# A change to a kernel

A Trainium2 kernel in Tile. Each change is traced through the code before it is run; then its result is given, and at the end why.

## The inputs

From the reference program:

~~~python
D_MODEL = 1024
BATCH = 1
SEQ = 512
DEPTH = 2
GRID_W = 64
CTX_LEN = 256
NORM_EPS = 1e-6
HEAD_DIM = 64
DIFF_HEADS = 4
DIFF_VDIM = 2 * HEAD_DIM
DIFF_WIDTH = DIFF_HEADS * DIFF_VDIM
DIFF_PROJ = 3 * DIFF_WIDTH
DIFF_SUBLN_EPS = 1e-5
Q_BLOCK = 128
ROPE_BASE = 10000.0
ROPE_AXIS_DIM = HEAD_DIM // 2
RWKV_HEADS = 8
RWKV_WIDTH = RWKV_HEADS * HEAD_DIM
DECAY_LORA = 64
ICLR_LORA = 64
GATE_LORA = 128
RWKV_PROJ = 3 * RWKV_WIDTH + DECAY_LORA + ICLR_LORA + GATE_LORA
RWKV_SPLITS = (RWKV_WIDTH, 2 * RWKV_WIDTH, 3 * RWKV_WIDTH, 3 * RWKV_WIDTH + DECAY_LORA, 3 * RWKV_WIDTH + DECAY_LORA + ICLR_LORA)
RWKV_GN_EPS = 64e-5
EVEN_PROJ = DIFF_PROJ + RWKV_PROJ
MIX_WIDTH = DIFF_WIDTH + RWKV_WIDTH
SSM_INNER = 2 * D_MODEL
SSM_HEAD_DIM = 64
SSM_HEADS = SSM_INNER // SSM_HEAD_DIM
SSM_GROUPS = 4
SSM_HEADS_PER_GROUP = SSM_HEADS // SSM_GROUPS
SSM_STATE = 128
SSM_CONV = 5
SSM_CHUNK = 128
SSM_CONV_CH = SSM_INNER + 2 * SSM_GROUPS * SSM_STATE
SSM_NORM_EPS = 1e-5
~~~

The reference program's inputs, by name, type and shape:

~~~text
x: float32 [1, 512, 1024]
c: float32 [1, 1024]
ctx: float32 [1, 256, 1024]
c_ctx: float32 [1024]
ada_w: float32 [2, 1024, 6144]
ada_b: float32 [2, 6144]
norm_mix: float32 [2, 1024]
norm_ffn: float32 [2, 1024]
ev_w_in: float32 [1, 1024, 3328]
ev_w_out: float32 [1, 1024, 1024]
diff_lambda: float32 [1, 4, 64]
diff_subln: float32 [1, 128]
rwkv_mu: float32 [1, 2, 1792]
rwkv_w0: float32 [1, 2, 512]
rwkv_w_up: float32 [1, 2, 64, 512]
rwkv_a0: float32 [1, 2, 512]
rwkv_a_up: float32 [1, 2, 64, 512]
rwkv_g_up: float32 [1, 128, 512]
rwkv_k_k: float32 [1, 512]
rwkv_k_a: float32 [1, 512]
rwkv_r_k: float32 [1, 8, 64]
rwkv_ln_w: float32 [1, 512]
rwkv_ln_b: float32 [1, 512]
ssm_w_in: float32 [1, 1024, 5184]
ssm_conv_w: float32 [1, 5, 3072]
ssm_conv_b: float32 [1, 3072]
ssm_dt_bias: float32 [1, 2, 32]
ssm_a_log: float32 [1, 2, 32]
ssm_d: float32 [1, 32]
ssm_norm_w: float32 [1, 2048]
ssm_w_out: float32 [1, 2048, 1024]
ffn_w_up: float32 [2, 1024, 5632]
ffn_conv_w: float32 [2, 3, 2816]
ffn_conv_b: float32 [2, 2816]
ffn_w_down: float32 [2, 2816, 1024]
final_norm: float32 [1024]
~~~

## The kernel

This version passes the check below. Parts that the changes do not touch are left out, as marked.

~~~python
import math
from contextlib import ExitStack
import numpy as np
import concourse.bass as bass
from concourse import mybir
F32 = mybir.dt.float32
F32R = mybir.dt.float32r
AF = mybir.ActivationFunctionType
ALU = mybir.AluOpType
AX = mybir.AxisListType
PSUM = bass.MemoryType.PSUM
DRAM = bass.MemoryType.DRAM
D = 1024
KD = 8
NCTX = 256
NLAT = 512
T = 768
EVEN = 3328
SSM_IN = 5184
HID = 2816
NH = 22
EPS = 1e-6
CDEC = math.exp(-0.5)
def param_layout():
    cols = {}
    n = 0
    for name, w in (
        ("ada_b", 96), ("norm_mix", 16), ("norm_ffn", 16), ("final_norm", 8),
        ("mu", 28), ("w0", 8), ("a0", 8), ("k_k", 4), ("k_a", 4), ("r_k", 4), ("ln_w", 4), ("ln_b", 4),
        ("subln", 1), ("lamv", 256), ("conv_w", 120), ("conv_b", 24), ("norm_w", 16), ("ffn_cw", 132),
        ("ffn_cb", 44), ("dt_bias", 1), ("a_log", 1), ("d", 16),
    ):
        cols[name] = (n, w)
        n += w
    return cols, n
PCOLS, NPAR = param_layout()
def const_layout():
    cols = {}
    n = 0
    for name, w in (("ident", 128), ("bd", 128), ("mask", 128), ("triu", 128), ("tril", 128), ("rc", 512), ("rs", 512)):
        cols[name] = (n, w)
        n += w
    return cols, n
CCOLS, NCST = const_layout()
# ... lines 45 to 47 left out
    def put(name, v):
        o, w = CCOLS[name]
        c[:, o:o + w] = v
# ... lines 51 to 66 left out
def host_layout(inp):
    f = {k: np.asarray(v) for k, v in inp.items()}
    par = np.zeros((128, NPAR), np.float32)
    def put(name, v):
        o, w = PCOLS[name]
        par[:, o:o + w] = v
    def cols(v):
        return np.ascontiguousarray(v).reshape(-1, 128).T
# ... lines 75 to 83 left out
    put("dt_bias", np.tile(f["ssm_dt_bias"].reshape(64), 2)[:, None])
    put("a_log", np.tile(f["ssm_a_log"].reshape(64), 2)[:, None])
# ... lines 86 to 97 left out
SEG_ALL = ((1, 0, NCTX), (0, NCTX, T))
SEG_LAT = ((0, 0, NLAT),)
def build(tc, a, out, dump=None, stop=None):
    nc = tc.nc
    V, S, G, PE, SY = nc.vector, nc.scalar, nc.gpsimd, nc.tensor, nc.sync
    if dump is None:
        def dump(name, ap):
            return None
    def act(o, i, func, bias=0.0, scale=1.0, **kw):
        S.activation(out=o, in_=i, func=func, bias=bias, scale=scale, **kw)
    def tt(o, x, y, op):
        V.tensor_tensor(out=o, in0=x, in1=y, op=op)
    def ts(o, x, s1, op0, s2=None, op1=None):
        if op1 is None:
            V.tensor_scalar(out=o, in0=x, scalar1=s1, scalar2=None, op0=op0)
        else:
            V.tensor_scalar(out=o, in0=x, scalar1=s1, scalar2=s2, op0=op0, op1=op1)
    def stt(o, x, s, y, op0, op1):
        V.scalar_tensor_tensor(out=o, in0=x, scalar=s, in1=y, op0=op0, op1=op1)
    def split(hi, lo, src):
        act(hi, src, AF.Copy)
        tt(lo, src, hi.bitcast(F32), ALU.subtract)
    HALF = ((0, slice(0, 64), slice(64, 128)), (1, slice(64, 128), slice(0, 64)))
    MUL, ADD, SUB, MAX, MIN = ALU.mult, ALU.add, ALU.subtract, ALU.max, ALU.min
    with ExitStack() as es:
        cp = es.enter_context(tc.tile_pool(name="cp", bufs=1))
        wp = es.enter_context(tc.tile_pool(name="wp", bufs=3))
        pd = None
        wsp = None
        dr = es.enter_context(tc.tile_pool(name="dr", bufs=1, space=DRAM))
        par = cp.tile([128, NPAR], F32, name="par")
        cst = cp.tile([128, NCST - 1024], F32, name="cst")
        SY.dma_start(out=par, in_=a["par"])
        SY.dma_start(out=cst, in_=a["cst"][:, 0:NCST - 1024])
        def P(name, i=0, n=1):
            o, w = PCOLS[name]
            return par[:, o + i:o + i + n]
        def C(name):
            o, w = CCOLS[name]
            return cst[:, o:o + w]
        ident = C("ident")
        bd = C("bd")
        small = cp.tile([128, 16], F32, name="small")
        V.memset(small[:, 0:1], 1.0)
        ones = small[:, 0:1]
        mod = cp.tile([128, 2, 48, 2], F32, name="mod")
        am = cp.tile([128, 2, 2, 8, 2], F32, name="am")
        cs = cp.tile([128, KD, 32], F32, name="cs")
        V.memset(cs, 0.0)
        ct = cp.tile([128, KD, 2], F32, name="ct")
        SY.dma_start(out=ct, in_=a["cT"])
        act(cs[:, :, 0:2], ct, AF.Silu)
        def wload(src, k, m):
            w = wp.tile([128, 8, 128], F32, tag="ws", name="ws")
            SY.dma_start(out=w[:, 0:k, 0:m], in_=src.rearrange("(k p) m -> p k m", p=128))
            return w[:, 0:k, 0:m]
        def wsplit(src, k):
            w = wload(src, k, 128)
            hi = wsp.tile([128, 8, 128], F32R, tag="wh", name="wh")[:, 0:k, :]
            lo = wsp.tile([128, 8, 128], F32R, tag="wl", name="wl")[:, 0:k, :]
            split(hi, lo, w)
            return hi, lo
        def mm3(ps, whl, xhl, k0, nk, segs, first=True, last=True, xk0=0):
            wh, wl = whl
            xh, xl = xhl
            for k in range(nk):
                for j, (w, x) in enumerate(((wh, xh), (wh, xl), (wl, xh))):
                    for po, lo, hi in segs:
                        PE.matmul(ps[:, po:po + hi - lo], lhsT=w[:, k0 + k, :], rhs=x[:, xk0 + k, lo:hi],
                                  start=(first and k == 0 and j == 0), stop=(last and k == nk - 1 and j == 2))
        DSEG = ((256, 0, NCTX), (512, NCTX, T))
        LSEG = ((512, 0, NLAT),)
        LSEG_OFF = ((512, NCTX, T),)
        def dense_ps():
            return pd.tile([128, 1024], F32, tag="d", name="dps")
        def ada(layer, blocks, pool, tag="t", bufs=1):
            for b0 in range(blocks[0], blocks[1], 4):
                ps = pool.tile([128, 512], F32, tag=tag, name="adaps", bufs=bufs)
                for g in range(4):
                    b = b0 + g
                    w = wload(a["ada_w"][layer][:, b * 128:(b + 1) * 128], KD, 128)
                    for k in range(KD):
                        PE.matmul(ps[32 * g:32 * g + 32, 0:128], lhsT=cs[:, k, :], rhs=w[:, k, :],
                                  start=(k == 0), stop=(k == KD - 1))
                ev = wp.tile([128, 128], F32, tag="adaev", name="adaev", bufs=2)
                act(ev, ps[:, 0:128], AF.Copy)
                PE.transpose(ps[:, 128:256], ev, ident)
                tt(mod[:, layer, b0:b0 + 4, :],
                   ps[:, 128:256].rearrange("p (g c) -> p g c", g=4)[:, :, 0:2],
                   P("ada_b", layer * 48 + b0, 4).unsqueeze(2).to_broadcast([128, 4, 2]), ADD)
        def prep_am(layer, which, pname):
            stt(am[:, layer, which], mod[:, layer, 8 + 24 * which:16 + 24 * which, :], 1.0,
                P(pname, layer * 8, 8).unsqueeze(2).to_broadcast([128, 8, 2]), ADD, MUL)
        def rsqrt_small(v, n):
            w = wp.tile([128, 4, 48], F32, tag="rsq", name="rsq", bufs=2)
            r, t = w[:, 0, 0:n], w[:, 1, 0:n]
            act(r, v, AF.Sqrt)
            V.reciprocal(out=r, in_=r)
            tt(t, r, r, MUL)
            tt(t, t, v, MUL)
            ts(t, t, -0.5, MUL, 1.5, ADD)
            tt(r, r, t, MUL)
            return r
        def bcast_rows(ps, off, r, nt):
            for i in range(nt):
                PE.matmul(ps[:, off + i * 128:off + (i + 1) * 128], lhsT=r[:, i:i + 1].to_broadcast([128, 128]),
                          rhs=ident, start=True, stop=True)
        def bcast_heads(ps, off, r, nt):
            for i in range(nt):
                for e in range(2):
                    PE.matmul(ps[64 * e:64 * e + 64, off + i * 128:off + (i + 1) * 128],
                              lhsT=r[:, 2 * i + e:2 * i + e + 1].to_broadcast([128, 64]), rhs=ident, start=True, stop=True)
        def norm_rows(x, sqf, n, nk, col, scale, eps, ps=None):
# ... lines 211 to 219 left out
            v = wp.tile([128, 48], F32, tag="rsv", name="rsv", bufs=2)[:, 0:nt]
# ... lines 221 to 224 left out
        def norm_mod(pool, x, h, layer, which, segs, n):
            rs = norm_rows(lambda k: x[:, k, :], lambda k: pool.tile([128, n], F32, tag="sq", name="sq", bufs=2),
                           n, KD, ones, 1.0 / D, EPS)
            hh, hl = h
            for k in range(KD):
                t = pool.tile([128, n], F32, tag="nt", name="nt", bufs=2)
                tt(t, x[:, k, :], rs, MUL)
                for c, lo, hi in segs:
                    act(t[:, lo:hi], t[:, lo:hi], AF.Identity, bias=mod[:, layer, 24 * which + k, c:c + 1],
                        scale=am[:, layer, which, k, c:c + 1])
                split(hh[:, k, :], hl[:, k, :], t)
        xspill = dr.tile([128, KD, T], F32, name="xspill")
        projd = dr.tile([4, 128, 4, T], F32, name="projd")
        attd = dr.tile([128, 4, T], F32, name="attd")
        rwd = dr.tile([128, 4, T], F32, name="rwd")
        with ExitStack() as e0:
            pr0 = e0.enter_context(tc.tile_pool(name="pr0", bufs=1))
            wa = pr0.tile([128, T], F32, name="wa")
            gs = pr0.tile([128, T], F32, name="gs")
            with ExitStack() as e1:
                pd = e1.enter_context(tc.tile_pool(name="pd", bufs=2, space=PSUM))
                wsp = e1.enter_context(tc.tile_pool(name="wsp", bufs=2))
                p0 = e1.enter_context(tc.tile_pool(name="p0", bufs=1))
                pp = e1.enter_context(tc.tile_pool(name="pp", bufs=2, space=PSUM))
                hh = p0.tile([128, KD, T], F32R, name="hh")
                hl = p0.tile([128, KD, T], F32R, name="hl")
                with tc.tile_pool(name="px", bufs=1) as px:
                    x = px.tile([128, KD, T], F32, name="x")
# ... lines 253 to 262 left out
                p0 = e1.enter_context(tc.tile_pool(name="p0b", bufs=1))
                rot = p0.tile([128, 1024], F32, name="rot")
                SY.dma_start(out=rot, in_=a["cst"][:, NCST - 1024:NCST])
                NS = ((256, 0, 512), (512, 0, 256))
                lam = p0.tile([128, 8], F32, name="lam")
                lv = p0.tile([128, 2, 64], F32, name="lv")
# ... lines 269 to 276 left out
                subw = p0.tile([128, 1], F32, name="subw")
                ts(subw, P("subln"), 1.0 - lam_init, MUL)
                def proj0(m, base):
                    ps = dense_ps()
                    w = wsplit(a["ev_w_in"][:, base + m * 128:base + (m + 1) * 128], KD)
                    mm3(ps, w, hs, 0, KD, DSEG)
                    return ps
                def rope(ps, nm):
                    o = p0.tile([128, T], F32, tag=nm, name=nm, bufs=2)
                    act(o[:, 0:NCTX], ps[:, 256:512], AF.Copy)
                    sh = p0.tile([128, NLAT], F32, tag="rsh", name="rsh", bufs=1)
                    V.stream_shuffle(sh, ps[:, 512:1024], [(i + 16) % 32 for i in range(32)])
                    tt(o[:, NCTX:T], ps[:, 512:1024], rot[:, 0:512], MUL)
                    tt(sh, sh, rot[:, 512:1024], MUL)
                    tt(o[:, NCTX:T], o[:, NCTX:T], sh, ADD)
                    return o
                def tr_evac(src_cols, hi, lo):
                    n = len(src_cols)
                    ps = pp.tile([128, 512], F32, tag="t", name="tps", bufs=1)
                    for i, sc in enumerate(src_cols):
                        PE.transpose(ps[:, i * 128:(i + 1) * 128], sc, ident)
                    v = ps[:, 0:n * 128].rearrange("p (n c) -> p n c", c=128)
                    split(hi, lo, v)
                def stack_q(qT):
                    qs = [p0.tile([128, T], F32R, tag="qs%d" % m, name="qs") for m in range(2)]
                    for m, own, oth in HALF:
                        act(qs[m][own], qT[own], AF.Copy)
                        tt(qs[m][oth], qT[own], qs[m][own].bitcast(F32), SUB)
                    return qs
                def stack_k(kT):
                    ka = [p0.tile([128, T], F32R, tag="ka%d" % m, name="ka") for m in range(2)]
                    kl = [p0.tile([128, T], F32R, tag="kl%d" % m, name="kl") for m in range(2)]
                    for m, own, oth in HALF:
                        act(ka[m][own], kT[own], AF.Copy)
                        act(ka[m][oth], kT[own], AF.Copy)
                        tt(kl[m][own], kT[own], ka[m][own].bitcast(F32), SUB)
                        act(kl[m][oth], kl[m][own].bitcast(F32), AF.Copy)
                    return ka, kl
                def softmax_units(qs, ks, q0, nq, nk, vbase, aTh, aTl):
                    ka, kl = ks
                    st = p0.tile([128, 8], F32, tag="st", name="st", bufs=2)
                    pr = p0.tile([128, 2, T], F32, tag="pr", name="pr", bufs=1)
                    s = pp.tile([128, 1536], F32, tag="s", name="s", bufs=1)
# ... lines 320 to 335 left out
                    aa = p0.tile([128, T], F32, tag="aa", name="aa", bufs=2)
# ... lines 337 to 342 left out
                def attention(h, qs, ks, vT):
                    ot = p0.tile([128, T], F32, tag="ot", name="ot", bufs=2)
                    vh = p0.tile([128, 6, 128], F32R, tag="vh", name="vh", bufs=1)
                    vl = p0.tile([128, 6, 128], F32R, tag="vl", name="vl", bufs=1)
                    for k0, k1 in ((0, 4), (4, 6)):
                        tr_evac([vT[:, kk * 128:(kk + 1) * 128] for kk in range(k0, k1)], vh[:, k0:k1, :], vl[:, k0:k1, :])
                    for q0, nqt, nk, o0 in ((0, 2, 256, 0), (256, 4, T, 256)):
                        aTh = p0.tile([128, 6, 512], F32R, tag="aTh", name="aTh", bufs=1)
                        aTl = p0.tile([128, 6, 512], F32R, tag="aTl", name="aTl", bufs=1)
                        for qq in range(nqt):
                            softmax_units(qs, ks, q0 + qq * 128, qq, nk, 0, aTh, aTl)
                        po = pp.tile([128, 512], F32, tag="t", name="tps", bufs=1)
# ... lines 355 to 360 left out
                    rs = norm_rows(lambda k: ot, lambda k: p0.tile([128, T], F32, tag="sqa", name="sqa", bufs=1),
                                   T, 1, ones, 1.0 / 128, 1e-5, ps=pp.tile([128, 1536], F32, tag="s", name="s", bufs=1)[:, 0:1024])
                    stt(ot, ot, subw, rs, MUL, MUL)
                    SY.dma_start(out=attd[:, h, :], in_=ot)
                for h in range(4):
                    ps = proj0(8 + h, 0)
                    vT = p0.tile([128, T], F32, tag="vT", name="vT", bufs=1)
# ... lines 368 to 374 left out
                muc = p0.tile([128, 14], F32, name="muc")
                tt(muc, P("mu", 0, 14), P("mu", 14, 14), ADD)
                ts(muc, muc, -1.0, MUL, 1.0, ADD)
                def tshift(j):
                    ps = proj0(j, 1536)
                    o = p0.tile([128, T], F32, tag="tsh", name="tsh", bufs=3)
                    act(o, ps[:, 256:1024], AF.Copy, scale=muc[:, j:j + 1])
                    for lo, hi in ((0, NCTX), (NCTX, T)):
                        stt(o[:, lo + 1:hi], ps[:, 256 + lo:256 + hi - 1], P("mu", j), o[:, lo + 1:hi], MUL, ADD)
                        stt(o[:, lo:hi - 1], ps[:, 256 + lo + 1:256 + hi], P("mu", 14 + j), o[:, lo:hi - 1], MUL, ADD)
                    return o
# ... lines 386 to 392 left out
                for j in (4, 5, 6, 7, 0, 1, 2, 3, 8, 9, 10, 11):
# ... lines 394 to 396 left out
                    if q == 1:
                        kr = p0.tile([128, T], F32, tag="kr", name="kr", bufs=4)
                        act(kr, o, AF.Copy, scale=P("k_k", j % 4))
                        krs.append(kr)
                    if j == 7:
                        ps = pp.tile([128, 1536], F32, tag="s", name="s", bufs=1)
                        for m, kr in enumerate(krs):
                            sq = p0.tile([128, T], F32, tag="sqa", name="sqa", bufs=1)
# ... lines 405 to 408 left out
                        v = wp.tile([128, 48], F32, tag="rsv", name="rsv", bufs=2)
                        ts(v, ps[:, 0:48], 1e-12, MAX)
                        r = rsqrt_small(v, 48)
                        for m, kr in enumerate(krs):
                            ps = pp.tile([128, 1536], F32, tag="s", name="s", bufs=1)
# ... lines 414 to 419 left out
            with ExitStack() as e2:
                pw = e2.enter_context(tc.tile_pool(name="pw", bufs=1))
                pq = e2.enter_context(tc.tile_pool(name="pq", bufs=2, space=PSUM))
                lora = pw.tile([128, 2, 512], F32, name="lora")
                SY.dma_start(out=lora, in_=a["lora"])
                gup = pw.tile([128, 512], F32, name="gup")
                SY.dma_start(out=gup, in_=a["g_up"])
                hb = pw.tile([128, 24], F32, name="hb")
# ... lines 428 to 431 left out
                bdr = pw.tile([128, 4, 128], F32, name="bdr")
                bdm = pw.tile([128, 128], F32, name="bdm")
# ... lines 434 to 436 left out
                rmask = pw.tile([128, 1024], F32, name="rmask")
                V.memset(rmask, 1.0)
                V.memset(rmask.rearrange("p (c t) -> p c t", t=64)[:, :, 0:1], 0.0)
                mask = C("mask")
                def load_slice(q, t0, nm):
                    t = pw.tile([128, 4, 256], F32, tag=nm, name=nm, bufs=1)
                    SY.dma_start(out=t, in_=projd[q, :, :, t0:t0 + 256])
                    return t
# ... lines 445 to 447 left out
                for gi in range(3):
                    chunks = {}
                    mt = pw.tile([128, 32, 64], F32, tag="mt", name="mt", bufs=1)
                    for d in range(2):
                        t0 = (gi * 256, (0, 512, 256)[gi])[d]
                        rs_, ks_, kks_ = (load_slice(q, t0, nm) for q, nm in ((0, "slr"), (1, "slk"), (3, "slkk")))
# ... lines 454 to 459 left out
                        sg = pw.tile([128, 4, 256], F32, tag="sg", name="sg", bufs=1)
                        ta = pw.tile([128, 4, 256], F32, tag="ta", name="ta", bufs=1)
                        for m2 in range(2):
                            zp = pq.tile([128, 2, 256], F32, tag="za", name="za")
                            ap_ = pq.tile([128, 2, 256], F32, tag="za", name="za")
# ... lines 465 to 476 left out
                        V.tensor_tensor_scan(out=sgf, data0=rmask, data1=sgf, initial=0.0, op0=MUL, op1=ADD)
                        wx = pw.tile([128, 4, 4, 65], F32, tag="wx", name="wx", bufs=1)
                        V.memset(wx[:, :, :, 0:1], 1.0)
                        act(wx[:, :, :, 1:65], sg.rearrange("p m (c t) -> p m c t", t=64), AF.Exp, scale=-CDEC)
                        act(sg, sg, AF.Exp, scale=CDEC)
                        kd = pw.tile([128, 4, 256], F32, tag="kd", name="kd", bufs=1)
# ... lines 483 to 488 left out
                        if t0 not in kds:
                            kds[t0] = pw.tile([128, 4, 256], F32, tag="kds", name="kds", bufs=2)
# ... lines 491 to 493 left out
                        g1 = pw.tile([128, 4, 4, 2, 64], F32, tag="g1", name="g1", bufs=1)
# ... lines 495 to 500 left out
                        if d == 1:
                            vr = pw.tile([128, 4, 256], F32, tag="vr", name="vr", bufs=1)
# ... lines 503 to 505 left out
                        for c in range(4):
# ... lines 507 to 509 left out
                            z = pw.tile([128, 4, 2, 128], F32, tag="z", name="z", bufs=8)
# ... lines 511 to 513 left out
                            wc = pw.tile([128, 4], F32, tag="wc", name="wc", bufs=8)
                            V.tensor_copy(wc, wx[:, :, c, 64])
                            ar = pw.tile([128, 4, 64], F32, tag="ar", name="ar", bufs=8)
                            gp = [pq.tile([128, 4, 128], F32, tag="g", name="g") for _ in range(2)]
# ... lines 518 to 523 left out
                            for par_, own, oth in HALF:
                                p_ = gp[par_]
                                tt(mt[own, u0:u0 + 4, :], p_[own, :, 0:64],
                                   mask[own, 0:64].unsqueeze(1).to_broadcast([64, 4, 64]), MUL)
                                tt(ar[own], p_[own, :, 64:128],
                                   mask[own, 64:128].unsqueeze(1).to_broadcast([64, 4, 64]), MUL)
                                tt(z[oth, :, par_, :], p_[oth],
                                   mask[oth].unsqueeze(1).to_broadcast([64, 4, 128]), MUL)
                            kb = pw.tile([128, 4, 128], F32, tag="kb", name="kb", bufs=8)
                            tp = pq.tile([128, 4, 128], F32, tag="g", name="g")
# ... lines 534 to 536 left out
                            vv = pw.tile([128, 4, 2, 64], F32, tag="vv", name="vv", bufs=8)
                            ck.update(z=z, wc=wc, ar=ar, kb=kb, vv=vv, t0=t0)
                            if c % 2 == 1:
                                tp = pq.tile([128, 4, 128], F32, tag="g", name="g")
                                for m in range(4):
                                    PE.transpose(tp[:, m, :], vr[:, m, c * 64 - 64:c * 64 + 64], ident)
                                for cc, rows in ((c - 1, slice(0, 64)), (c, slice(64, 128))):
                                    for par_, own, oth in HALF:
                                        act(chunks[d, cc]["vv"][oth, :, par_, :], tp[rows, :, 64 * par_:64 * par_ + 64], AF.Copy)
                    dd = pw.tile([128, 32, 32], F32, tag="dd", name="dd", bufs=1)
                    dt_ = pw.tile([128, 32, 32], F32, tag="dt", name="dt", bufs=1)
                    xt = pw.tile([128, 32, 64], F32, tag="xt", name="xt", bufs=1)
# ... lines 549 to 553 left out
                    V.memset(dd.rearrange("p t s -> p (t s)")[:, ::33], 1.0)
# ... lines 555 to 559 left out
                    x1 = pw.tile([128, 32, 32], F32, tag="x1", name="x1", bufs=1)
                    for i in range(2):
# ... lines 562 to 564 left out
                        V.memset(xt[B1[i], :, 0:32], 0.0)
                    qt = dt_
                    for st_ in range(2):
                        for u2 in range(2):
                            mp = pq.tile([128, 16, 32], F32, tag="g", name="g")
# ... lines 570 to 584 left out
                    for c in range(4):
                        for d in range(2):
# ... lines 587 to 597 left out
                            rp = pq.tile([128, 4, 64], F32, tag="c", name="c", bufs=3)
# ... lines 599 to 601 left out
                            rh = pw.tile([128, 4, 64], F32, tag="rh", name="rh", bufs=2)
                            act(rh, rp, AF.Copy)
                            yp = pq.tile([128, 4, 64], F32, tag="c", name="c", bufs=3)
# ... lines 605 to 608 left out
                            up = pq.tile([128, 4, 64], F32, tag="c", name="c", bufs=3)
# ... lines 610 to 614 left out
                            sp = pq.tile([128, 4, 64], F32, tag="c", name="c", bufs=3)
# ... lines 616 to 621 left out
                            nst = pw.tile([128, 4, 64], F32, tag="st%d" % d, name="st", bufs=2)
# ... lines 623 to 628 left out
                            if t0 not in yts:
                                yts[t0] = pw.tile([128, 4, 256], F32, tag="yt", name="yt", bufs=2)
# ... lines 631 to 638 left out
                    for t0 in ((0,), (), (256, 512))[gi]:
                        y = yts[t0]
                        kd = kds[t0]
                        rsl = load_slice(0, t0, "slr")
                        vsl = load_slice(2, t0, "slv")
                        tt(kd, kd, rsl, MUL)
                        for m2 in range(2):
                            ms = slice(2 * m2, 2 * m2 + 2)
                            ps = pq.tile([128, 2, 256], F32, tag="g", name="g")
# ... lines 648 to 650 left out
                            ps = pq.tile([128, 2, 256], F32, tag="g", name="g")
# ... lines 652 to 654 left out
                        sq = pw.tile([128, 4, 256], F32, tag="sg", name="sg", bufs=1)
                        act(sq, y, AF.Square)
                        ps = pq.tile([128, 512], F32, tag="g", name="g")
# ... lines 658 to 662 left out
                        v = wp.tile([128, 48], F32, tag="rsv", name="rsv", bufs=2)[:, 0:16]
                        ts(v, ps[:, 0:16], 1.0 / 64, MUL, 64e-5, ADD)
                        r = rsqrt_small(v, 16)
                        for m2 in range(2):
                            ms = slice(2 * m2, 2 * m2 + 2)
                            ps = pq.tile([128, 2, 256], F32, tag="g", name="g")
# ... lines 669 to 679 left out
                            ps = pq.tile([128, 2, 256], F32, tag="g", name="g")
# ... lines 681 to 694 left out
        def residual(x, ps, layer, gidx, m, segs, off):
            for c, lo, hi in segs:
                stt(x[:, m, lo:hi], ps[:, off + lo:off + hi], mod[:, layer, gidx * 8 + m, c:c + 1], x[:, m, lo:hi], MUL, ADD)
        def ffn(layer, x, segs, n, msegs, pool):
            off = 1024 - n
            hh = pool.tile([128, KD, n], F32R, name="fhh")
            hl = pool.tile([128, KD, n], F32R, name="fhl")
# ... lines 702 to 704 left out
            def upj(col):
                ps = dense_ps()
                mm3(ps, wsplit(up[:, col * 128:(col + 1) * 128], KD), (hh, hl), 0, KD, msegs)
                return ps
            for j0, j1 in ((0, 8), (8, 16), (16, 22)):
                acts = []
                for j in range(j0, j1):
                    ps = upj(NH + j)
                    t = pool.tile([128, n], F32, tag="fg", name="fg", bufs=2)
# ... lines 714 to 721 left out
                    ah = pool.tile([128, n], F32R, tag="ah", name="ah", bufs=12)
                    al = pool.tile([128, n], F32R, tag="al", name="al", bufs=12)
# ... lines 724 to 732 left out
        def load_split(pool, dst, k, src, n):
            f = pool.tile([128, n], F32, tag="lsp", name="lsp", bufs=3)
            SY.dma_start(out=f, in_=src)
            split(dst[0][:, k, :], dst[1][:, k, :], f)
        with ExitStack() as e3:
            pxr = e3.enter_context(tc.tile_pool(name="pxr", bufs=1, side="right"))
            x = pxr.tile([128, KD, T], F32, name="x0")
            SY.dma_start(out=x, in_=a["xT"])
            with ExitStack() as e:
                pd = e.enter_context(tc.tile_pool(name="pd1", bufs=3, space=PSUM))
                wsp = e.enter_context(tc.tile_pool(name="wsp1", bufs=2))
                pm = e.enter_context(tc.tile_pool(name="pm", bufs=1))
                mix = (pm.tile([128, KD, T], F32R, name="mh"), pm.tile([128, KD, T], F32R, name="ml"))
# ... lines 746 to 752 left out
            with ExitStack() as e:
                pd = e.enter_context(tc.tile_pool(name="pd2", bufs=4, space=PSUM))
                wsp = e.enter_context(tc.tile_pool(name="wsp2", bufs=2))
                pf = e.enter_context(tc.tile_pool(name="pf", bufs=1))
# ... lines 757 to 760 left out
            gyd = dr.tile([16, 128, NLAT], F32, name="gyd")
            SY.dma_start(out=xspill, in_=x)
            with ExitStack() as e:
                pd = e.enter_context(tc.tile_pool(name="pd3", bufs=2, space=PSUM))
                ps_ = e.enter_context(tc.tile_pool(name="ps3", bufs=4, space=PSUM))
                wsp = e.enter_context(tc.tile_pool(name="wsp3", bufs=2))
                ph = e.enter_context(tc.tile_pool(name="ph", bufs=1))
                h1 = (ph.tile([128, KD, T], F32R, name="h1h"), ph.tile([128, KD, T], F32R, name="h1l"))
                with tc.tile_pool(name="pn", bufs=1) as pn:
                    norm_mod(pn, x, h1, 1, 0, SEG_ALL, T)
                e3.close()
                def sps(w=512):
                    return ps_.tile([128, 512], F32, tag="s", name="sps")[:, 0:w]
                def proj1(c0, msegs):
                    ps = dense_ps()
                    mm3(ps, wsplit(a["ssm_w_in"][:, c0:c0 + 128], KD), h1, 0, KD, msegs)
                    return ps
                pm = e.enter_context(tc.tile_pool(name="pm1", bufs=1))
                ch = pm.tile([128, NLAT], F32R, name="ch")
                eh = pm.tile([128, NLAT], F32R, name="eh")
                nbt = pm.tile([128, 4, 64], F32, name="nbt")
                wdt = pm.tile([128, 6, 64], F32, name="wdt")
                dec = pm.tile([128, 4, 64], F32, name="dec")
                i2 = pm.tile([128, 64], F32R, name="i2")
                idr = pm.tile([128, 128], F32R, name="idr")
                mneg = pm.tile([128, 2, 4, 128], F32R, name="mneg")
                tt(i2, ident[:, 0:64], ident[:, 64:128], ADD)
                act(idr, ident, AF.Copy)
                BIG = 2.0 ** 100
                for d, nm in ((0, "triu"), (1, "tril")):
                    ts(mneg[:, d], C(nm).unsqueeze(1).to_broadcast([128, 4, 128]), BIG, MUL, -BIG, ADD)
                R = slice(64, 128)
                RF, RB = slice(64, 96), slice(96, 128)
                with tc.tile_pool(name="pt", bufs=1) as pt:
                    def tl(nm):
                        return pt.tile([128, T], F32, name=nm)[R]
# ... lines 797 to 819 left out
                    na = pt.tile([128, 1], F32, name="na")
# ... lines 821 to 824 left out
                    rm = pt.tile([128, T], F32, name="rm")
# ... lines 826 to 830 left out
                    cum = pt.tile([128, T], F32, name="cum")
                    daf = pt.tile([128, T], F32, name="daf")
# ... lines 833 to 837 left out
                    wtt = pt.tile([128, T], F32, name="wtt")
# ... lines 839 to 843 left out
                    ec = pt.tile([128, NLAT], F32, name="ec")
                    act(ec[R], cl, AF.Exp)
                    for dst, src in ((ch, cl), (eh, ec[R])):
                        hi_ = pt.tile([128, NLAT], F32R, tag="hi_", name="hi_", bufs=1)
# ... lines 848 to 850 left out
                    et = pt.tile([128, 4], F32, name="et")
                    act(et[RF], ec[RF, 127::128], AF.Copy)
                    act(et[RB], ec[RB, 0::128], AF.Copy)
                    dg = pt.tile([128, 4, 64], F32, name="dg")
                    onm = pt.tile([128, 128], F32, name="onm")
# ... lines 856 to 869 left out
                pm = e.enter_context(tc.tile_pool(name="pm2", bufs=1))
                def conv1(ps, ci, segs, off, o):
                    n = o.shape[-1]
                    cw = [P("conv_w", i * 24 + ci) for i in range(5)]
                    act(o, ps[:, off:1024], AF.Identity, bias=P("conv_b", ci), scale=cw[2])
                    for _, lo, hi in segs:
                        for i in (0, 1, 3, 4):
                            s_ = i - 2
                            a0, a1 = lo + max(0, -s_), hi - max(0, s_)
                            stt(o[:, a0:a1], ps[:, off + a0 + s_:off + a1 + s_], cw[i], o[:, a0:a1], MUL, ADD)
                    act(o, o, AF.Silu)
                def to_tok(dst, src, nt):
                    for i0 in range(0, nt, 4):
                        i1 = min(nt, i0 + 4)
                        ps = sps()
                        for i in range(i0, i1):
                            PE.transpose(ps[:, (i - i0) * 128:(i - i0 + 1) * 128], src[:, i * 128:(i + 1) * 128], ident)
                        act(dst[:, i0:i1, :], ps[:, 0:(i1 - i0) * 128].rearrange("p (n c) -> p n c", c=128), AF.Copy)
                for g in range(4):
                    bf = pm.tile([128, T], F32, tag="bf", name="bf")
                    conv1(proj1(4096 + g * 128, DSEG), 16 + g, SEG_ALL, 256, bf)
                    bt = pm.tile([128, 6, 128], F32, tag="bt", name="bt")
                    to_tok(bt, bf, 6)
                    cf = pm.tile([128, NLAT], F32, tag="cf", name="cf", bufs=2)
                    conv1(proj1(4608 + g * 128, LSEG_OFF), 20 + g, SEG_LAT, 512, cf)
                    cb = pm.tile([128, NLAT], F32, tag="cb", name="cb")
# ... lines 896 to 900 left out
                    xt_ = pm.tile([128, 6, 512], F32, tag="xt", name="xt", bufs=2)
                    xf = []
                    for j in range(4):
                        o = pm.tile([128, T], F32, tag="xf", name="xf", bufs=4)
# ... lines 905 to 908 left out
                    for j in range(4):
                        o = pm.tile([128, NLAT], F32, tag="sz", name="sz", bufs=5)
# ... lines 911 to 914 left out
                    for d in range(2):
                        hs0 = slice(d * 32 + 8 * g, d * 32 + 8 * g + 8)
                        def xw_of(tt_):
                            xw = pm.tile([128, 512], F32, tag="xw", name="xw", bufs=2)
                            tt(xw.rearrange("p (h q) -> p h q", h=8), xt_[:, tt_, :].rearrange("p (h q) -> p h q", h=8),
                               wdt[:, tt_, hs0].unsqueeze(2).to_broadcast([128, 8, 64]), MUL)
                            return xw
# ... lines 922 to 925 left out
                        hc = pm.tile([128, 512], F32, tag="hst", name="hst", bufs=9)
                        act(hc, ps, AF.Copy)
                        hst[d][order[0]] = hc
                        for n_ in range(3):
# ... lines 930 to 932 left out
                            hn = pm.tile([128, 512], F32, tag="hst", name="hst", bufs=9)
# ... lines 934 to 939 left out
                    for j in range(4):
                        yb = ps_.tile([128, 512], F32, tag="y", name="y", bufs=1) if False else None
                        mms = []
                        for e_ in range(2):
                            hd = 8 * g + 2 * j + e_
                            ex = []
                            for d in range(2):
# ... lines 947 to 950 left out
                                x_ = pm.tile([128, 512], F32, tag="ex", name="ex", bufs=3)
# ... lines 952 to 955 left out
                            m_ = pm.tile([128, 512], F32, tag="m_", name="m_", bufs=2)
# ... lines 957 to 959 left out
                        t1 = pm.tile([128, 512], F32, tag="t1", name="t1", bufs=2)
                        t2 = pm.tile([128, 512], F32, tag="t2", name="t2", bufs=1)
                        for d, t_ in ((0, t1), (1, t2)):
                            ix = d * 32 + 8 * g + 2 * j
                            sel = pm.tile([128, 2, 64], F32R, tag="sel", name="sel", bufs=2)
# ... lines 965 to 982 left out
                        gt = pm.tile([128, 512], F32, tag="gy", name="gy", bufs=5)
# ... lines 984 to 986 left out
                    for j in range(4):
                        sq = pm.tile([128, 512], F32, tag="t2", name="t2", bufs=1)
# ... lines 989 to 992 left out
                    v = wp.tile([128, 48], F32, tag="rsv", name="rsv", bufs=2)[:, 0:4]
# ... lines 994 to 1002 left out
        with ExitStack() as e3:
            pxr = e3.enter_context(tc.tile_pool(name="pxr1", bufs=1, side="right"))
            x = pxr.tile([128, KD, NLAT], F32, name="x1")
            SY.dma_start(out=x, in_=xspill[:, :, NCTX:T])
            with ExitStack() as e:
                pd = e.enter_context(tc.tile_pool(name="pd4", bufs=3, space=PSUM))
                wsp = e.enter_context(tc.tile_pool(name="wsp4", bufs=2))
                pm = e.enter_context(tc.tile_pool(name="pm4", bufs=1))
                mix = (pm.tile([128, 16, NLAT], F32R, name="mh1"), pm.tile([128, 16, NLAT], F32R, name="ml1"))
# ... lines 1012 to 1020 left out
            with ExitStack() as e:
                pd = e.enter_context(tc.tile_pool(name="pd5", bufs=4, space=PSUM))
                wsp = e.enter_context(tc.tile_pool(name="wsp5", bufs=2))
                pf = e.enter_context(tc.tile_pool(name="pf1", bufs=1))
                ffn(1, x, SEG_LAT, NLAT, LSEG, pf)
                rs = norm_rows(lambda k: x[:, k, :], lambda k: pf.tile([128, NLAT], F32, tag="sq", name="sq", bufs=2),
                               NLAT, KD, ones, 1.0 / D, EPS)
                for k in range(KD):
                    o = pf.tile([128, NLAT], F32, tag="nt", name="nt", bufs=2)
                    stt(o, x[:, k, :], P("final_norm", k), rs, MUL, MUL)
                    SY.dma_start(out=out[:, k, :], in_=o)
_OUT = (128, KD, NLAT)
def kernel(**inputs):
# ... lines 1034 to 1038 left out
    aps = {k[3:]: nc.dram_tensor(k, v.shape, mybir.dt.from_np(v.dtype), kind="ExternalInput").ap() for k, v in arrays.items()}
    out = nc.dram_tensor("out_0", _OUT, F32, kind="ExternalOutput").ap()
# ... lines 1041 to 1046 left out
~~~

## The check

Each version is built for the chip and then run in the instruction-level simulator with its race detector on. The run must end, and the outputs must be finite and agree with the reference within bounds. A version can fail by a data race, a semaphore race, a deadlock, NaN or inf, wrong values, a read of memory that it has not written, or a refusal by the build. The simulator fills memory that was never written with NaN and refuses most reads of bytes that still belong to an earlier tile. Tile gives a tile its slot at its first write; tiles of one tag take their slots in the order in which the code first writes them, while other ready work may be reordered; a deadlock over slots is found when the kernel is built. The race detector takes semaphore waits and drains, with what follows from them, as order. Queue order serves between TensorE's matmuls and transposes, except in the row-tile case below; on another engine it does not order a compute instruction's write after an earlier compute instruction's read, whatever the distance. It also counts as data races, when nothing orders them, two engines on one PSUM bank and 32-partition quadrant, reads included; two matmuls from different row tiles of one tiling mode into one bank and quadrant; and two Pool instructions in which different Q7 cores both read or both write the same 16 partitions, the cores being counted from each operand's start partition. A wait on an engine's compute instruction covers its earlier compute instructions. Most reads of SBUF or PSUM bytes last written under another tensor's name are refused, padding included.

## Change 1, to the kernel above

~~~diff
--- before.py
+++ after.py
@@ -5,6 +5,7 @@
 from concourse import mybir
 F32 = mybir.dt.float32
 F32R = mybir.dt.float32r
+BF16 = mybir.dt.bfloat16
 AF = mybir.ActivationFunctionType
 ALU = mybir.AluOpType
 AX = mybir.AxisListType
@@ -121,7 +122,7 @@
     MUL, ADD, SUB, MAX, MIN = ALU.mult, ALU.add, ALU.subtract, ALU.max, ALU.min
     with ExitStack() as es:
         cp = es.enter_context(tc.tile_pool(name="cp", bufs=1))
-        wp = es.enter_context(tc.tile_pool(name="wp", bufs=3))
+        wp = es.enter_context(tc.tile_pool(name="wp", bufs=2))
         pd = None
         wsp = None
         dr = es.enter_context(tc.tile_pool(name="dr", bufs=1, space=DRAM))
@@ -173,12 +174,14 @@
         def ada(layer, blocks, pool, tag="t", bufs=1):
             for b0 in range(blocks[0], blocks[1], 4):
                 ps = pool.tile([128, 512], F32, tag=tag, name="adaps", bufs=bufs)
-                for g in range(4):
-                    b = b0 + g
-                    w = wload(a["ada_w"][layer][:, b * 128:(b + 1) * 128], KD, 128)
-                    for k in range(KD):
-                        PE.matmul(ps[32 * g:32 * g + 32, 0:128], lhsT=cs[:, k, :], rhs=w[:, k, :],
-                                  start=(k == 0), stop=(k == KD - 1))
+                src = a["ada_w"][layer][:, b0 * 128:(b0 + 4) * 128].rearrange("(k p) m -> p k m", p=128)
+                for k0 in range(0, KD, 2):
+                    w = wp.tile([128, 2, 512], F32, tag="ws", name="aws")
+                    SY.dma_start(out=w, in_=src[:, k0:k0 + 2, :])
+                    for k in range(2):
+                        for g in range(4):
+                            PE.matmul(ps[32 * g:32 * g + 32, 0:128], lhsT=cs[:, k0 + k, :], rhs=w[:, k, g * 128:(g + 1) * 128],
+                                      start=(k0 + k == 0), stop=(k0 + k == KD - 1))
                 ev = wp.tile([128, 128], F32, tag="adaev", name="adaev", bufs=2)
                 act(ev, ps[:, 0:128], AF.Copy)
                 PE.transpose(ps[:, 128:256], ev, ident)
@@ -395,7 +398,7 @@
                     o = tshift(j)
                     SY.dma_start(out=projd[q, :, j % 4, :], in_=o)
                     if q == 1:
-                        kr = p0.tile([128, T], F32, tag="kr", name="kr", bufs=4)
+                        kr = p0.tile([128, T], F32, tag="qT" if j < 6 else "kT", name="kr", bufs=2)
                         act(kr, o, AF.Copy, scale=P("k_k", j % 4))
                         krs.append(kr)
                     if j == 7:
@@ -434,12 +437,12 @@
                 ts(bdm, bd, 1.0 / 64, MUL)
                 for m in range(4):
                     ts(bdr[:, m, :], bd, P("r_k", m), MUL)
-                rmask = pw.tile([128, 1024], F32, name="rmask")
+                rmask = pw.tile([128, 256], F32, name="rmask")
                 V.memset(rmask, 1.0)
-                V.memset(rmask.rearrange("p (c t) -> p c t", t=64)[:, :, 0:1], 0.0)
+                V.memset(rmask[:, ::64], 0.0)
                 mask = C("mask")
-                def load_slice(q, t0, nm):
-                    t = pw.tile([128, 4, 256], F32, tag=nm, name=nm, bufs=1)
+                def load_slice(q, t0, nm, bufs=1):
+                    t = pw.tile([128, 4, 256], F32, tag=nm, name=nm, bufs=bufs)
                     SY.dma_start(out=t, in_=projd[q, :, :, t0:t0 + 256])
                     return t
                 state = [None, None]
@@ -448,9 +451,10 @@
                 for gi in range(3):
                     chunks = {}
                     mt = pw.tile([128, 32, 64], F32, tag="mt", name="mt", bufs=1)
+                    pre = {}
                     for d in range(2):
                         t0 = (gi * 256, (0, 512, 256)[gi])[d]
-                        rs_, ks_, kks_ = (load_slice(q, t0, nm) for q, nm in ((0, "slr"), (1, "slk"), (3, "slkk")))
+                        rs_, ks_, kks_ = (load_slice(q, t0, nm, b) for q, nm, b in ((0, "slr", 2), (1, "slk", 1), (3, "slkk", 2)))
                         if d == 1:
                             rv, kv, kkv = (x[:, :, ::-1] for x in (rs_, ks_, kks_))
                             wv = wa[:, t0:t0 + 256][:, ::-1]
@@ -474,9 +478,10 @@
                                 act(ta[:, m, :], ap_[:, mm, :], AF.Tanh, bias=hb[:, 8 + 4 * d + m:9 + 4 * d + m], scale=0.5)
                         sgf = sg.rearrange("p m t -> p (m t)")
                         ts(sgf, sgf, 0.5, MUL, 0.5, ADD)
-                        V.tensor_tensor_scan(out=sgf, data0=rmask, data1=sgf, initial=0.0, op0=MUL, op1=ADD)
-                        wx = pw.tile([128, 4, 4, 65], F32, tag="wx", name="wx", bufs=1)
-                        V.memset(wx[:, :, :, 0:1], 1.0)
+                        for m in range(4):
+                            V.tensor_tensor_scan(out=sg[:, m, :], data0=rmask, data1=sg[:, m, :], initial=0.0, op0=MUL, op1=ADD)
+                        wx = pw.tile([128, 4, 4, 65], F32, tag="wx", name="wx", bufs=2)
+                        G.memset(wx[:, :, :, 0:1], 1.0)
                         act(wx[:, :, :, 1:65], sg.rearrange("p m (c t) -> p m c t", t=64), AF.Exp, scale=-CDEC)
                         act(sg, sg, AF.Exp, scale=CDEC)
                         kd = pw.tile([128, 4, 256], F32, tag="kd", name="kd", bufs=1)
@@ -491,7 +496,7 @@
                             V.tensor_copy(kds[t0], kdn)
                         else:
                             tt(kds[t0], kds[t0], kdn, ADD)
-                        g1 = pw.tile([128, 4, 4, 2, 64], F32, tag="g1", name="g1", bufs=1)
+                        g1 = pw.tile([128, 4, 4, 2, 64], F32, tag="g1", name="g1", bufs=2)
                         for par_, own, oth in HALF:
                             for src, slot in ((ta, par_), (kd, 1 - par_)):
                                 tt(g1[own, :, :, slot, :].rearrange("p m c t -> p (m c) t"),
@@ -503,7 +508,20 @@
                             act(vr, vs_[:, :, ::-1], AF.Copy)
                         else:
                             vr = vs_
-                        for c in range(4):
+                        vvs = []
+                        for c2 in range(2):
+                            tp = pq.tile([128, 4, 128], F32, tag="g", name="g")
+                            for m in range(4):
+                                PE.transpose(tp[:, m, :], vr[:, m, c2 * 128:c2 * 128 + 128], ident)
+                            for rows in (slice(0, 64), slice(64, 128)):
+                                vv = pw.tile([128, 4, 2, 64], F32, tag="vv", name="vv", bufs=8)
+                                vvs.append(vv)
+                                for par_, own, oth in HALF:
+                                    act(vv[oth, :, par_, :], tp[rows, :, 64 * par_:64 * par_ + 64], AF.Copy)
+                        pre[d] = (t0, rv, kkv, wx, g1, vvs)
+                    for c in range(4):
+                        for d in range(2):
+                            t0, rv, kkv, wx, g1, vvs = pre[d]
                             ck = {}
                             chunks[d, c] = ck
                             cs_ = slice(c * 64, c * 64 + 64)
@@ -523,46 +541,41 @@
                             u0 = d * 16 + c * 4
                             for par_, own, oth in HALF:
                                 p_ = gp[par_]
-                                tt(mt[own, u0:u0 + 4, :], p_[own, :, 0:64],
-                                   mask[own, 0:64].unsqueeze(1).to_broadcast([64, 4, 64]), MUL)
+                                act(mt[own, u0:u0 + 4, :], p_[own, :, 0:64], AF.Copy)
+                                act(z[oth, :, par_, :], p_[oth], AF.Copy)
                                 tt(ar[own], p_[own, :, 64:128],
                                    mask[own, 64:128].unsqueeze(1).to_broadcast([64, 4, 64]), MUL)
-                                tt(z[oth, :, par_, :], p_[oth],
-                                   mask[oth].unsqueeze(1).to_broadcast([64, 4, 128]), MUL)
+                                zz = z[oth, :, par_, :].rearrange("p m (k t) -> p m k t", k=2)
+                                G.affine_select(out=zz, in_=zz, pattern=[[0, 4], [1, 2], [1, 64]], compare_op=ALU.is_ge,
+                                                fill=0.0, base=-1, channel_multiplier=-1)
                             kb = pw.tile([128, 4, 128], F32, tag="kb", name="kb", bufs=8)
                             tp = pq.tile([128, 4, 128], F32, tag="g", name="g")
                             for m in range(4):
                                 PE.transpose(tp[:, m, :], g1[:, m, c].rearrange("p s t -> p (s t)"), ident)
                             act(kb, tp, AF.Copy)
-                            vv = pw.tile([128, 4, 2, 64], F32, tag="vv", name="vv", bufs=8)
-                            ck.update(z=z, wc=wc, ar=ar, kb=kb, vv=vv, t0=t0)
-                            if c % 2 == 1:
-                                tp = pq.tile([128, 4, 128], F32, tag="g", name="g")
-                                for m in range(4):
-                                    PE.transpose(tp[:, m, :], vr[:, m, c * 64 - 64:c * 64 + 64], ident)
-                                for cc, rows in ((c - 1, slice(0, 64)), (c, slice(64, 128))):
-                                    for par_, own, oth in HALF:
-                                        act(chunks[d, cc]["vv"][oth, :, par_, :], tp[rows, :, 64 * par_:64 * par_ + 64], AF.Copy)
-                    dd = pw.tile([128, 32, 32], F32, tag="dd", name="dd", bufs=1)
-                    dt_ = pw.tile([128, 32, 32], F32, tag="dt", name="dt", bufs=1)
+                            ck.update(z=z, wc=wc, ar=ar, kb=kb, vv=vvs[c], t0=t0)
+                    dd = pw.tile([128, 32, 32], F32, tag="sg", name="dd", bufs=1)
+                    dt_ = pw.tile([128, 32, 32], F32, tag="ta", name="dt", bufs=1)
                     xt = pw.tile([128, 32, 64], F32, tag="xt", name="xt", bufs=1)
                     B0 = (slice(0, 32), slice(64, 96))
                     B1 = (slice(32, 64), slice(96, 128))
                     for i in range(2):
                         V.transpose(out=dd[B0[i]], in_=mt[B0[i], :, 0:32].rearrange("p u t -> p t u"))
                         V.transpose(out=dd[B1[i]], in_=mt[B1[i], :, 32:64].rearrange("p u t -> p t u"))
+                    G.affine_select(out=dd, in_=dd, pattern=[[1, 32], [-1, 32]], compare_op=ALU.is_ge, fill=0.0, base=-1,
+                                    channel_multiplier=0)
                     V.memset(dd.rearrange("p t s -> p (t s)")[:, ::33], 1.0)
                     for k in range(1, 31):
                         n = 31 - k
                         tt(dt_[:, 0:n, 0:k], dd[:, k + 1:32, k:k + 1].to_broadcast([128, n, k]),
                            dd[:, k:k + 1, 0:k].to_broadcast([128, n, k]), MUL)
                         tt(dd[:, k + 1:32, 0:k], dd[:, k + 1:32, 0:k], dt_[:, 0:n, 0:k], ADD)
-                    x1 = pw.tile([128, 32, 32], F32, tag="x1", name="x1", bufs=1)
+                    x1 = pw.tile([128, 32, 32], F32, tag="kd", name="x1", bufs=1)
                     for i in range(2):
                         V.transpose(out=xt[B0[i], :, 0:32].rearrange("p u t -> p t u"), in_=dd[B0[i]])
                         V.transpose(out=xt[B1[i], :, 32:64].rearrange("p u t -> p t u"), in_=dd[B1[i]])
                         V.transpose(out=x1[B0[i]].rearrange("p u s -> p s u"), in_=dd[B0[i]].rearrange("p t s -> p s t"))
-                        V.memset(xt[B1[i], :, 0:32], 0.0)
+                        G.memset(xt[B1[i], :, 0:32], 0.0)
                     qt = dt_
                     for st_ in range(2):
                         for u2 in range(2):
@@ -599,7 +612,7 @@
                             for m in range(4):
                                 for par_, own, oth in HALF:
                                     PE.matmul(rp[own, m, :], lhsT=z[:, m, par_, 0:64], rhs=vv[:, m, par_, :], start=True, stop=True)
-                            rh = pw.tile([128, 4, 64], F32, tag="rh", name="rh", bufs=2)
+                            rh = pw.tile([128, 4, 64], F32, tag="rh", name="rh", bufs=1)
                             act(rh, rp, AF.Copy)
                             yp = pq.tile([128, 4, 64], F32, tag="c", name="c", bufs=3)
                             for m in range(4):
@@ -639,7 +652,7 @@
                     for t0 in ((0,), (), (256, 512))[gi]:
                         y = yts[t0]
                         kd = kds[t0]
-                        rsl = load_slice(0, t0, "slr")
+                        rsl = load_slice(0, t0, "slr", 2)
                         vsl = load_slice(2, t0, "slv")
                         tt(kd, kd, rsl, MUL)
                         for m2 in range(2):
~~~

### Trace

1. Diff in order.
- `BF16` name: added, unused.
- `wp` bufs 3 to 2: only tag `ws` takes the default in the printed lines.
- `ada`: weights arrive as `[128, 2, 512]`, with four g groups interleaved.
- `kr`: tags `qT`/`kT`, two slots each.
- `rmask`: 256 columns, and one scan per m.
- `slr`, `slkk`, `wx`, `g1`: two slots; `wx` column 0 is set by Pool.
- Loop split: preparation for both d, then c outer and d inner; `vv` is made early.
- `mt`, `z`: raw ACT copies; `affine_select` on Pool masks `z` and `dd`.
- `dd`, `dt_`, `x1`: tags `sg`, `ta`, `kd`. `xt` memset moves to Pool; `rh` bufs 1.

2. `ada`. A `ws` tile is 2*512*4 = 4096 bytes, equal to 8*128*4. First trip k0=0, k=0: g=0..3 start at partitions 0, 32, 64, 96 of one bank. Four groups are now open together. The Trainium skill's PSUM page gives `first_mm` a zero region of bank times written quadrants, so each start clears only its own 32 partitions. A middle trip, k0=4, k=1, uses `cs[:, 5, :]` and `w[:, 1, g*128:...]`, row block 5 on both sides. The last is k0=6, k=1, stop at 7. All matmuls use K=128, so there are no different row tiles. The sum is the same.

3. `kr`. j=4,5 take `qT`, j=6,7 take `kT`: four live tiles in four slots of `[128, T]`. Earlier holders were attention inputs, read before in code order. The q/k setup is left out, but its readers precede this loop. No slot cycle.

4. Scan. `rmask[:, ::64]` hits columns 0, 64, 128, 192. Each m row restarts with factor 0 at its column 0, as the old mask did at multiples of 64 over 1024. For m=0 and m=3 alike, `initial=0.0` agrees.

5. Space in the RWKV phase, bytes. Added: 4096 (`slr`) + 4096 (`slkk`) + 4160 (`wx`) + 8192 (`g1`) = 20544. Removed: 3072 + 3*4096 + 1024 + 4096 (`ws`) = 20480. Growth is 64.
Total of `pw`: constants 4096+2048+96+2048+512+1024 = 9824; slices 8192+4096+4096+8192 = 24576; `mt` 8192; `sg`, `ta`, `kd` 12288; `wx` 8320; `kds` 8192; `g1` 16384; `vr` 4096; `z` 32768; `wc` up to 256; `ar` 8192; `kb` 16384; `vv` 16384; `xt` 8192; `rh` 1024; states 4096; `yt` 8192. Sum 187360. `pr0` is 6144, `cp` about 8000, `wp` 8192+1024+1536+384 = 11136. The whole is about 212640, against about 212,800. It fits by roughly 200 bytes on the printed tiles.

6. Values carried by `pre`. Does the chunk loop read something d=1 has overwritten? It unpacks `t0, rv, kkv, wx, g1, vvs` for its own d. `slr`, `slkk`, `wx`, `g1` need two live tiles and have two. `slk`, `kd`, `ta`, `sg` have one, and are consumed before `pre[d]` in the printed uses. The lines that fill `z` and issue the Gram matmuls are left out; their inputs cannot be checked fully.

7. `vv`. For c2=0 the columns are 0:128, rows 0:64 are chunk 0 and 64:128 chunk 1; c2=1 gives chunks 2 and 3. The old code used `c*64-64` at c=1 and 3, the same windows. Eight tiles per gi fit eight slots; gi+1 takes them after gi's readers in code order. `vr` and `slv` are read before d=1 replaces them.

8. Masks. `zz` is kept where -1 - p + k + t >= 0: the first half needs t > p, the second t >= p. That is the strict and inclusive form expected for `kk` and `r`; the lines filling `mask` are left out. For `oth` = 64:128, p must count from the operand's start; the Trainium skill does not say, and this stays a risk.
`dd` at partition u holds (t, s) and keeps t - s - 1 >= 0, strict lower; the diagonal is then set to 1 by `V.memset`, after the select by Tile's overlap tracking. At t=1, s=0 the entry is kept; at t=0, s=31 it is dropped.

9. Raw `mt`. Block rows 0:32, columns 32:64 always has t > s and needed no mask. Block rows 32:64, columns 0:32 is now nonzero; the two printed transposes skip it. The matmuls that read `mt` are left out. Raw entries stay finite: decay is at most about 0.607*64 = 39 in the exponent, near 1e17.

10. Reused tags. `dd` is fully written by four transposes over partitions 0:128. `x1` is written on `B0` only, but that was so before. `sq` takes `sg` after the state loop. Code order of first writes gives no cycle.

11. PSUM. ACT copies `p_[own]` and VectorE multiplies the same bank. Tile serializes two engines on one bank within a tensor. In this change Pool touches only SBUF `z`, `dd`, `wx`, `xt`.

12. Pool neighbours. The select on `z[64:128]` uses cores 0..3, and the `dd` select uses cores 4..7 on those partitions. Likewise `xt[32:64]` uses cores 0,1 where `dd` used 2,3. No printed data dependency runs between these pairs. They are different tiles, with no common byte. If the core rule is applied per partition without regard to address, and Tile adds no wait, this would be a race. Where bytes are shared (`z` select after the ACT copy, `dd` select before `V.memset`), Tile's dependencies give the waits. This item cannot be fully closed from the code.

13. `rh` with one slot: the next ACT copy waits for the PE reads of the last one, issued earlier. It costs time only.

14. Weighing. No certain fault was found. The first possible fault is the Pool core overlap of step 12, then the partition origin and unseen `mt` readers. The riskiest new access is the in-place `G.affine_select(out=zz, in_=zz, ...)`; `act(z[oth, :, par_, :], p_[oth], AF.Copy)` writes all its bytes first, and Tile orders the two. The forecast is a pass, with the Pool question as the main doubt.

Verdict before the run: it passes the check (chance of passing: 66 in 100).

### Result

The version passed the check.

## Why change 1 passed

A near version deadlocked:

~~~text
DeadlockException: Deadlock detected!
Tile slv_3315 (needed by I-3316, InstDMACopy from kernel.py::446) is waiting for a slot of tag 'slv' (without tag= or offset=, a tile's tag is its name) of pool 'pw' (bufs=1); all of that tag's slots are held by slv_3262.
Tile za_4371 (needed by I-4373, InstMatmult from kernel.py::471) is waiting for a slot of tag 'za' (without tag= or offset=, a tile's tag is its name) of pool 'pq' (bufs=2); all of that tag's slots are held by za_4361, za_4362.
[cut]
~~~

From that version to this one:

~~~diff
--- before.py
+++ after.py
@@ -509,8 +509,18 @@
                         else:
                             vr = vs_
-                        pre[d] = (t0, rv, kkv, wx, g1, vr)
+                        vvs = []
+                        for c2 in range(2):
+                            tp = pq.tile([128, 4, 128], F32, tag="g", name="g")
+                            for m in range(4):
+                                PE.transpose(tp[:, m, :], vr[:, m, c2 * 128:c2 * 128 + 128], ident)
+                            for rows in (slice(0, 64), slice(64, 128)):
+                                vv = pw.tile([128, 4, 2, 64], F32, tag="vv", name="vv", bufs=8)
+                                vvs.append(vv)
+                                for par_, own, oth in HALF:
+                                    act(vv[oth, :, par_, :], tp[rows, :, 64 * par_:64 * par_ + 64], AF.Copy)
+                        pre[d] = (t0, rv, kkv, wx, g1, vvs)
                     for c in range(4):
                         for d in range(2):
-                            t0, rv, kkv, wx, g1, vr = pre[d]
+                            t0, rv, kkv, wx, g1, vvs = pre[d]
                             ck = {}
                             chunks[d, c] = ck
@@ -544,13 +554,5 @@
                                 PE.transpose(tp[:, m, :], g1[:, m, c].rearrange("p s t -> p (s t)"), ident)
                             act(kb, tp, AF.Copy)
-                            vv = pw.tile([128, 4, 2, 64], F32, tag="vv", name="vv", bufs=8)
-                            ck.update(z=z, wc=wc, ar=ar, kb=kb, vv=vv, t0=t0)
-                            if c % 2 == 1:
-                                tp = pq.tile([128, 4, 128], F32, tag="g", name="g")
-                                for m in range(4):
-                                    PE.transpose(tp[:, m, :], vr[:, m, c * 64 - 64:c * 64 + 64], ident)
-                                for cc, rows in ((c - 1, slice(0, 64)), (c, slice(64, 128))):
-                                    for par_, own, oth in HALF:
-                                        act(chunks[d, cc]["vv"][oth, :, par_, :], tp[rows, :, 64 * par_:64 * par_ + 64], AF.Copy)
+                            ck.update(z=z, wc=wc, ar=ar, kb=kb, vv=vvs[c], t0=t0)
                     dd = pw.tile([128, 32, 32], F32, tag="sg", name="dd", bufs=1)
                     dt_ = pw.tile([128, 32, 32], F32, tag="ta", name="dt", bufs=1)
~~~

The weak place is tag `slv` with one slot. The change runs the preparation for both d before any chunk, so d=1 loads `slv` while d=0's tile may still be wanted, since for d=0 `vr = vs_` is that tile itself.

The near version kept `vr` in `pre[d]` and transposed it inside the chunk loop, at c=1 and c=3. The message says `slv_3315` waits for the slot held by `slv_3262`. The listing is cut, so the full cycle is only likely. Reading `vr` for d=1 at c=1 needs the second `slv` tile. The first is released only after d=0's transposes at c=3, whose `tp` of tag `g` is first written after that of c=1, d=1. The `za` wait is likely a consequence.

In this version `PE.transpose(tp[:, m, :], vr[:, m, c2 * 128:c2 * 128 + 128], ident)` finishes with `vr` inside the preparation, and `vvs` carries the result. Each d needs four of the eight `vv` slots. The deciding rule comes from the check's text: a tile gets its slot at its first write, in code order within a tag. The near version's deadlock gives no program.

On a chip. No chip run of this version is shown, and a pass in the simulator leaves that open.

The trace in hindsight. The forecast was right. 

Step 7 decided it with "`vr` and `slv` are read before d=1 replaces them", but only in a line: it did not trace the order of tag `g`, and step 14 ranked `affine_select` as riskiest instead. The byte sum in step 5 recounts to about 212640 with `cp` at 8000, under about 212,800.

The result settles, for the simulator only, step 12's doubt over Pool cores on different tiles, step 8's partition origin and step 9's `mt` readers. Steps 3, 6, 8 and 9 rested partly on left-out lines.

To carry over. When a loop is split so that preparation for every direction runs before any consumer, list each one-slot tile the preparation loads and check that its last reader, aliases such as `vr = vs_` included, comes before the next load of that tag.
